# A change to a kernel

A Trainium2 kernel in raw Bass. Each change is traced through the code before it is run; then its result is given, and at the end why.

## The inputs

From the reference program:

~~~python
D_MODEL = 1024
BATCH = 1
SEQ = 256
DEPTH = 2
N_MIXERS = 2
N_RET_LAYERS = (DEPTH + 1) // 2
N_MLA_LAYERS = DEPTH // 2
DN_ALPHA = (2.0 * DEPTH) ** 0.25
DN_BETA = (8.0 * DEPTH) ** -0.25
LN_EPS = 1e-5
ROPE_BASE = 10000.0
RET_HEADS = 4
RET_DK = D_MODEL // RET_HEADS
RET_DV = 2 * RET_DK
RET_HK = RET_HEADS * RET_DK
RET_HV = RET_HEADS * RET_DV
RET_IN = 2 * RET_HK + 2 * RET_HV
RET_CHUNK = 128
MLA_HEADS = 8
MLA_NOPE = 128
MLA_ROPE = 64
MLA_VDIM = 128
MLA_Q_RANK = 384
MLA_KV_RANK = 256
MLA_IN = MLA_Q_RANK + MLA_KV_RANK + MLA_ROPE
MLA_QBLOCK = 128
PEER_HEADS = 8
PEER_NKEYS = 128
PEER_EXPERTS = PEER_NKEYS * PEER_NKEYS
PEER_DKEY = 256
PEER_HALF = PEER_DKEY // 2
PEER_TOPK = 16
PEER_TOKEN_BLOCK = 128
DEPTH_2 = 1
CHUNK = 64
QBLK = 128
MEM_LEN = 256
EPS = 1e-6
POOL_WIDTH = D_MODEL // 4
POOL_GROUPS = 4
POOL_GDIM = POOL_WIDTH // POOL_GROUPS
POOL_WINDOWS = (2, 4, 8, 16)
RWKV_WIDTH = D_MODEL // 4
RWKV_HEAD = 64
RWKV_HEADS = RWKV_WIDTH // RWKV_HEAD
def setup_inputs(seed=0):
    out = dict(first_inputs(seed))
    for name, value in second_inputs(seed + 1).items():
        if name != "x":
            out[name + "_2"] = value
    return out
def setup_inputs(seed=0):
    import zlib
    import numpy as np
    out = dict(_drawn_inputs(seed))
    spreads = {}
    factors = {'ret_gn_g': 8.0,
     'ret_gn_b': 7.889,
     'mla_q_norm': 8.0,
     'mla_kv_norm': 8.0,
     'mix_norm_g_2': 2.836,
     'pool_scale_2': 7.436,
     'rwkv_w2_2': 7.55,
     'rwkv_a0_2': 5.796,
     'rwkv_k_k_2': 6.921,
     'rwkv_k_a_2': 4.163,
     'rwkv_ln_w_2': 8.0,
     'rwkv_ln_b_2': 8.0,
     'diff_q_norm_2': 6.175,
     'diff_k_norm_2': 6.185,
     'diff_lk1_2': 4.37,
     'diff_lk2_2': 4.976,
     'diff_subln_2': 5.862,
     'xa_norm_g_2': 8.0,
     'mem_norm_g_2': 8.0,
     'xa_q_norm_2': 8.0,
     'xa_k_norm_2': 8.0,
     'ffn_norm_g_2': 12.47,
     'ffn_conv_b_2': 17.614}
    for name, (base, spread) in spreads.items():
        noise = np.random.default_rng([zlib.crc32(name.encode()), seed]).standard_normal(out[name].shape)
        drawn = base * np.exp(spread * noise) if base else spread * noise
        out[name] = __import__('jax').numpy.asarray(drawn.astype(out[name].dtype))
    for name, factor in factors.items():
        out[name] = (out[name] * factor).astype(out[name].dtype)
    return out
~~~

## The kernel

This version passes the check below. Parts that the changes do not touch are left out, as marked.

~~~python
from contextlib import ExitStack
import numpy as np
import concourse.bass as bass
from concourse import mybir
F32 = mybir.dt.float32
F32R = mybir.dt.float32r
I32 = mybir.dt.int32
U32 = mybir.dt.uint32
ALU = mybir.AluOpType
ACT = mybir.ActivationFunctionType
AX = mybir.AxisListType.X
P = 128
T = 256
TB = T // P
# ... lines 15 to 52 left out
PHASES = ("retention", "peer0", "mla", "peer1", "mixers", "cross", "ffn")
def rows(name, layer, k_tiles, c0, cols):
    return [(name, layer, k * P, P, ((c0, cols),)) for k in range(k_tiles)]
def weight_plan(phases):
    plan = []
    for phase in phases:
        if phase == "retention":
# ... lines 60 to 76 left out
        if phase == "mixers":
# ... lines 78 to 82 left out
        if phase == "cross":
            for n, w in enumerate(("xa_wk_2", "xa_wv_2", "xa_wq_2", "xa_wo_2")):
                plan.append((w, rows(w, 0, KD, 0, D)))
        if phase == "ffn":
# ... lines 87 to 92 left out
def constants():
# ... lines 94 to 109 left out
    for g, w in enumerate(POOL_WINDOWS):
# ... lines 111 to 114 left out
    before = np.concatenate([s < t, s <= t], 1).astype(np.float32)
# ... lines 116 to 139 left out
class Last:
    def __init__(self, step):
        self.step, self.counts, self.last = step, {}, None
    def next(self):
        return self.mark(self.step)
    def mark(self, sem, by=1):
        n = self.counts.setdefault(id(sem), Count())
        self.last = (sem, n.up(by))
        return sem, by
    def set(self, sem, n):
        self.counts[id(sem)] = Count(n)
        self.last = (sem, n)
# ... lines 152 to 155 left out
        self.of = {}
# ... lines 157 to 161 left out
class Memory:
    def __init__(self, base, start, size):
        self.base, self.at, self.end = base, start, start + size
    def take(self, *dims, parts=P):
        n = int(np.prod(dims))
        assert self.at + n <= self.end, ("SBUF", dims, self.at, self.end)
        v = self.base[0:parts, self.at:self.at + n]
        self.at += n
# ... lines 170 to 173 left out
def bcast(ap, axis, n):
    v = ap.unsqueeze(axis)
    return v.broadcast_to([*v.shape[:axis], n, *v.shape[axis + 1:]])
def build(nc, x, out, phases=PHASES):
    ctx = ExitStack()
    with ctx:
        def sem(name):
            return ctx.enter_context(nc.semaphore(name))
        ARENA = 32768
        LASTING = TB * D + 2 * P + RING * SLOT + 3072 + 3 * T + 640
        sb = ctx.enter_context(nc.sbuf_tensor("sb", [P, LASTING + ARENA], F32))
# ... lines 185 to 189 left out
        pair_at = lasting.at
        pair = lasting.take(3072)
        routes_at = lasting.at
        routes = lasting.take(3, T)
        stats = lasting.take(4, 2, 6)
        mv = lasting.take(2, 2)
        var8 = lasting.take(8, 2)
        rstd = lasting.take(16)
# ... lines 198 to 206 left out
        psum = ctx.enter_context(nc.psum_tensor("psum", [P, 8, BANK], F32))
        def ps(b0, n, parts=P):
            return psum[0:parts, b0:b0 + n, :].rearrange("p a b -> p (a b)")
        ring_loaded = [sem(f"ring_loaded{n}") for n in range(RING)]
        chunks_done = sem("chunks_done")
        psum_for_vec, psum_for_act = sem("psum_for_vec"), sem("psum_for_act")
        vec_served, act_served = sem("vec_served"), sem("act_served")
        vec_for_act, act_for_vec = sem("vec_for_act"), sem("act_for_vec")
        vec_for_pe, act_for_pe = sem("vec_for_pe"), sem("act_for_pe")
        vec_step, act_step = sem("vec_step"), sem("act_step")
        onehots_made, onehots_used = sem("onehots_made"), sem("onehots_used")
        gates_placed, routes_ready = sem("gates_placed"), sem("routes_ready")
# ... lines 219 to 225 stand in the diff
        begin, end, n_chunks = {}, {}, 0
        for key, chunks in plan:
            begin[key] = n_chunks
            n_chunks += len(chunks)
            end[key] = n_chunks
        chunk_size = {begin[key] + i: (k, sum(w for _, w in runs))
                      for key, chunks in plan for i, (_, _, _, k, runs) in enumerate(chunks)}
        hi_count, tile_count, split_count = {}, {}, {}
        for key, chunks in plan:
            if key not in WHOLE:
                mine = tile_count if key.startswith("peer") and key.endswith(("_u", "_v")) else hi_count
                for n in range(begin[key], end[key]):
                    split_count[n] = len(split_count) + 1
                    mine[n] = len(mine) + 1
        def whole(name):
# ... lines 241 to 256 stand in the diff
            if phase == "retention":
                a["qT"], a["kT"] = m.take(8, T), m.take(8, T)
                a["v"], a["g"] = m.take(TB, RET_HV), m.take(TB, RET_HV)
                a["y"] = m.take(TB, RET_HV)
                a["decay"] = m.take(4, TB * T)
                a["s"] = m.take(4, TB, T)
                a["tmp"] = m.take(2, 4, T)
                a["gn"] = m.take(2, RET_HV)
                a["ahead"] = m.take(2, TB * T)
                a["cos"], a["sin"] = m.take(T), m.take(T)
                a["posi"], a["ang"], a["turn"] = m.take(T), m.take(T), m.take(T)
                a["lg"] = m.take(8)
                a["freq"] = m.take(1)
                a["yT"] = a["v"].rearrange("p a b -> p (a b)").rearrange("p (k t) -> p k t", t=T)
                param(phase, a["posi"].bitcast(I32), everywhere(x["positions"][0]))
                param(phase, a["freq"], x["c_ret_freq"])
                param(phase, a["ahead"].rearrange("p a b -> p (a b)"), x["c_ahead"])
                param(phase, a["lg"], everywhere(whole("ret_log1m_decay")))
                param(phase, a["gn"][:, 0, :], everywhere(x["ret_gn_g"][0]))
                param(phase, a["gn"][:, 1, :], everywhere(x["ret_gn_b"][0]))
                norm_params(phase, m.take(2, D), "ln_mix_g", "ln_mix_b", 0)
            if phase.startswith("peer"):
# ... lines 279 to 282 left out
                late = Memory(sb, up.at, 8192)
# ... lines 284 to 293 left out
            if phase == "mla":
# ... lines 295 to 303 left out
                a["gain"] = m.take(Q_RANK + KV_RANK)
                param(phase, a["freq"], x["c_mla_freq"])
                param(phase, a["posi"].bitcast(I32), x["positions_cols"])
                param(phase, a["gain"][:, 0:Q_RANK], everywhere(x["mla_q_norm"][0]))
                param(phase, a["gain"][:, Q_RANK:], everywhere(x["mla_kv_norm"][0]))
                norm_params(phase, m.take(2, D), "ln_mix_g", "ln_mix_b", 1)
            if phase == "mixers":
# ... lines 311 to 316 left out
                late = Memory(sb, m.at, 2048)
                a["alibi"] = m.take(TB, 4, T)
                a["bt"], a["kt"] = late.take(*U, parts=C), late.take(*U, parts=C)
                late = Memory(sb, m.at, 2048)
# ... lines 321 to 324 left out
                a["sq"] = Memory(sb, m.at, D).take(2, 2 * T, parts=C)
# ... lines 326 to 335 left out
                late = Memory(sb, m.at, 2048)
                a["hn"] = m.take(TB, D)
                a["kk2"], a["kx"] = late.take(NH, T, parts=C), late.take(NH, T, parts=C)
                a["d"] = a["kk2"]
                late = Memory(sb, late.at - 2048, 2048)
                a["Tm"], a["TmT"] = late.take(*U, parts=C), late.take(*U, parts=C)
                late = Memory(sb, late.at - 2048, 2048)
                a["o"], a["osq"] = late.take(TB, 4, P), late.take(TB, 4, P)
                late = Memory(sb, m.at, 4112)
                a["z"] = m.take(16, T + 1, parts=C)
                a["lw"], a["L"], a["Pd"], a["Pp"] = (late.take(NH, T, parts=C) for _ in range(4))
                late = Memory(sb, late.at - 4096, 4096)
                a["tm"] = late.take(4, *U, parts=C)
                late, zm_at = Memory(sb, m.at, 4096), m.at
# ... lines 350 to 352 left out
                late = Memory(sb, late.at - 4096, 4096)
                a["rs"] = late.take(2, 8, T, parts=C)
                late = Memory(sb, m.at, 2048)
                a["ar"] = m.take(UN, 2, C, parts=C)
                a["pT"] = late.take(4, TB, T)
                late = Memory(sb, m.at, 4096)
# ... lines 359 to 362 left out
                late = Memory(sb, late.at - 3072, 3072)
# ... lines 364 to 367 left out
                param(phase, a["pool"].rearrange("p a b c -> p (a b c)"), x["c_pool"])
                param(phase, a["masks"], x["c_rwkv"])
                param(phase, a["pool_scale"], x["pool_scale_cols"])
                param(phase, a["pool_w"], x["pool_w_2"][0].rearrange("g c d -> c g d"))
                param(phase, a["w2"], x["rwkv_w2_2"][0])
                param(phase, a["a2"], x["rwkv_a2_2"][0])
                param(phase, a["g2"], x["rwkv_g2_2"][0].rearrange("(s p) c -> p s c", p=C))
                param(phase, a["ln"][:, 0, :], everywhere(x["rwkv_ln_w_2"][0], C))
                param(phase, a["ln"][:, 1, :], everywhere(x["rwkv_ln_b_2"][0], C))
                param(phase, a["channels"], x["channel_cols"])
                for i, name in enumerate(("diff_lq1_2", "diff_lk1_2", "diff_lq2_2", "diff_lk2_2")):
                    param(phase, a["lq"][:, i % 2, i // 2, :], everywhere(x[name][0]))
                param(phase, misc[:, 0:P], everywhere(x["diff_subln_2"][0]))
            if phase == "cross":
                a["mem"], a["mn"], a["hn"] = m.take(TB, D), m.take(TB, D), m.take(TB, D)
# ... lines 383 to 385 left out
                a["gain"] = m.take(2, XD)
                param(phase, a["mem"], x["mem_2"][0].rearrange("(b p) d -> p b d", p=P))
                a["norm"] = a["v"]
                param(phase, a["norm"][:, 0, :], everywhere(x["mem_norm_g_2"][0]))
                param(phase, a["norm"][:, 1, :], everywhere(x["xa_norm_g_2"][0]))
                param(phase, a["gain"][:, 0, :], everywhere(x["xa_k_norm_2"][0]))
                param(phase, a["gain"][:, 1, :], everywhere(x["xa_q_norm_2"][0]))
            if phase == "ffn":
                a["hn"], a["hid"] = m.take(TB, D), m.take(FF_TILES, T)
# ... lines 395 to 399 left out
                param(phase, a["taps_bias"], x["conv_cols"])
        gates_before, experts_before = {}, {}
        for n, phase in enumerate(p for p in phases if p.startswith("peer")):
# ... lines 403 to 407 left out
        def gp_less_j(gp, phase):
            base = gates_before[phase]
            gp.wait_ge(routes_ready, 1 + base // (2 * GROUPS))
            def group(t, upper, half):
                if upper or not isinstance(t, int):
                    gp.wait_ge(j_onehots, t + (base + upper * GROUPS - 1))
                gp.tensor_tensor(less_j[:, half], bcast(iota, 1, 4), bcast(routes[:, 1, bass.ds(t * 4, 4)], 2, P),
                                 ALU.subtract).then_inc(j_less, 1)
# ... lines 416 to 422 left out
        def _(sync):
# ... lines 424 to 430 left out
            def load(n, k, src):
# ... lines 432 to 436 left out
                dst = ring[0:k, n % RING, 0:cols]
                if len(src.shape) == 3:
                    dst = dst.rearrange("p (a b) -> p a b", a=src.shape[1])
                sync.dma_start(dst, src).then_inc(ring_loaded[n % RING], 16)
# ... lines 441 to 453 left out
                    load(n + r, P, src[r])
                with sync.Fori(1, NK // RING) as it:
                    for r in range(RING):
                        sync.wait_ge(chunk_split, it * RING + (split_count[n + r] - RING))
                        sync.dma_start(ring[:, (n + r) % RING, :], src[it * RING + r]).then_inc(ring_loaded[(n + r) % RING], 16)
                n += NK
            sync.wait_ge(phase_done, len(phases))
            for tb in range(TB):
                sync.dma_start(out[0, tb * P:(tb + 1) * P, :], h[:, tb, :]).then_inc(stored, 16)
            sync.wait_ge(stored, 16 * TB)
        @block.gpsimd
        def _(gp):
# ... lines 466 to 475 stand in the diff
            to_pe, act_to_pe = Count(), Count()
            def hold(bs):
                for who, served in banks.served.items():
                    owed = [banks.of[b][1] for b in bs if b in banks.of and banks.of[b][0] is served]
                    if owed:
                        pe.wait_ge(served, max(owed))
            def arrived(n):
                if n in split_count:
                    pe.wait_ge(chunk_split, split_count[n])
                else:
                    pe.wait_ge(ring_loaded[n % RING], 16 * (n // RING + 1))
            def parts(n):
                return ring_hi[:, n % SPLIT, :], ring_lo[:, n % SPLIT, :]
            def passes(o, a, b, first, last):
                for i, (p, q) in enumerate(((0, 0), (0, 1), (1, 0))):
# ... lines 491 to 493 left out
            def panel(key, lhs, form, b0, tiles, fed=None):
                kk = end[key] - begin[key]
                for k in range(kk):
                    if fed is not None and k >= fed and k % 4 == 0:
# ... lines 498 to 529 left out
            def stream_T(n, src=None):
                if src is not None:
                    pe.wait_ge(vec_for_pe, to_pe.up())
                elif n:
                    pe.wait_ge(phase_done, n)
                else:
                    pe.wait_ge(input_loaded, 64)
                src = h if src is None else src
# ... lines 538 to 544 left out
            def pe_retention(a):
                for n, who in enumerate("vvaaaa"):
# ... lines 547 to 586 left out
            def pe_peer(phase, a):
# ... lines 588 to 607 left out
                def hidden(n, split, i, buf, fresh=False):
# ... lines 609 to 612 left out
                    for k in range(KD):
                        for w, (p, q) in enumerate(((0, 0), (0, 1), (1, 0))):
# ... lines 615 to 652 left out
                def output(n, split, i, buf, first=False, last=False):
# ... lines 654 to 656 left out
                    for tb in range(TB):
                        for c in range(2):
                            for w, (p, q) in enumerate(((0, 0), (0, 1), (1, 0))):
# ... lines 660 to 766 left out
            def pe_mixers(a):
# ... lines 768 to 795 left out
                for w, (wt, slot) in enumerate((("w2", 12), ("a2", 13))):
# ... lines 797 to 826 left out
                for w, src in enumerate(("bt", "kt")):
# ... lines 828 to 897 left out
                for c in range(NC_):
# ... lines 899 to 902 left out
                    if c < NC_ - 1:
# ... lines 904 to 906 left out
                        for i, (lhs, rhs) in enumerate(terms):
# ... lines 908 to 953 left out
            def pe_cross(a):
                pe.wait_ge(vec_for_pe, to_pe.up())
                hold(range(4, 8))
                wait_all(transpose_in(lambda k, tb: a["mn"][:, tb, k * P:(k + 1) * P], KD, b0=4))
# ... lines 958 to 966 left out
                stream_T(0, a["hn"])
# ... lines 968 to 1005 left out
            for n, phase in enumerate(phases):
                if phase in ("mixers", "ffn"):
                    stream_T(n, A[phase]["hn"])
                elif phase != "cross":
                    stream_T(n)
                if phase == "retention":
                    pe_retention(A[phase])
                if phase == "mla":
                    pe_mla(A[phase])
                if phase == "mixers":
                    pe_mixers(A[phase])
                if phase == "cross":
                    pe_cross(A[phase])
                if phase == "ffn":
                    pe_ffn(A[phase])
                if phase.startswith("peer"):
                    pe_peer(phase, A[phase])
        @block.vector
        def _(vec):
            own = Last(vec_step)
            psum_v, from_act = Count(), Count()
            def done():
                vec.wait_ge(*own.last)
# ... lines 1029 to 1031 left out
            def lower(slot, part, count, k=P, wide=SLOT):
                vec.tensor_tensor(ring_lo[0:k, part, 0:wide], ring[0:k, slot, 0:wide], ring_hi[0:k, part, 0:wide].bitcast(F32),
                                  ALU.subtract).then_inc(chunk_split, 1)
# ... lines 1035 to 1053 left out
                split_to(end[key] + SPLIT)
                vec.wait_ge(chunks_done, end[key])
            def ln_stream(key, b0, phase):
                flat, norm = h.rearrange("p a b -> p (a b)"), A[phase]["norm"]
                panel_done(key)
                vec.scalar_tensor_tensor(flat, flat, ALPHA, ps(b0, 4), ALU.mult, ALU.add).then_inc(*own.mark(vec_served))
                done()
                for tb in range(TB):
                    for c in range(2):
                        vec.bn_stats(stats[:, 2 * tb + c, 0, :], h[:, tb, c * BANK:(c + 1) * BANK]).then_inc(*own.next())
                done()
                for tb in range(TB):
                    vec.bn_aggr(mv[:, tb, :], stats[:, 2 * tb:2 * tb + 2, 0, :]).then_inc(*own.next())
# ... lines 1067 to 1083 stand in the diff
                vec.tensor_copy(dst.rearrange("p a b -> p (a b)"), ps(b0, 2)).then_inc(*own.mark(vec_served))
            def take_split(hi, lo, b0, nb, wide=None):
                hi, lo = (v.rearrange("p a b -> p (a b)") for v in (hi, lo))
                src = ps(b0, nb)[:, 0:wide or nb * BANK]
                round_to(hi, src).then_inc(*own.next())
                done()
                vec.tensor_tensor(lo, src, hi.bitcast(F32), ALU.subtract).then_inc(*own.mark(vec_served))
                done()
            def feed(key, src, first=0):
                for k in range(first, end[key] - begin[key], 4):
                    if k >= KD:
                        split_to(begin[key] + k - 2)
# ... lines 1096 to 1100 left out
                    vec.tensor_tensor(lo, src[:, k:k + w, :], hi.bitcast(F32), ALU.subtract).then_inc(*own.mark(vec_for_pe))
                    done()
            def take_matrix(dst, b0=0):
                for i in range(2):
                    vec.wait_ge(psum_for_vec, psum_v.up())
                    take_split(dst[:, 0, 4 * i:4 * i + 4, :], dst[:, 1, 4 * i:4 * i + 4, :], b0 + 2 * i, 2)
            def reduced(dst, ang, turn, quarter):
# ... lines 1108 to 1113 left out
                vec.scalar_tensor_tensor(dst, turn, -TWO_PI_HI, ang, ALU.mult, ALU.add).then_inc(*own.next())
                done()
                vec.scalar_tensor_tensor(dst, turn, -TWO_PI_LO, dst, ALU.mult, ALU.add).then_inc(*own.next())
                done()
                if quarter:
                    vec.tensor_scalar(dst, dst, float(np.pi / 2), None, ALU.add).then_inc(*own.next())
                    done()
                vec.tensor_scalar(dst, dst, PI_IN, -PI_IN, ALU.min, ALU.max).then_inc(*own.next())
                done()
            def vec_retention(a, phase):
                split_to(2)
                vec.wait_ge(params_loaded, loads[phase])
# ... lines 1126 to 1142 left out
                cos, sin = bcast(a["cos"], 1, RET_HEADS), bcast(a["sin"], 1, RET_HEADS)
                for w, (dst, b0) in enumerate(((a["qT"], 4), (a["kT"], 0))):
                    panel_done(f"ret_in{w}")
                    src = ps(b0, 4).rearrange("p (h two t) -> p h two t", two=2, t=T)
                    to = dst.rearrange("p (h two) t -> p h two t", two=2)
# ... lines 1148 to 1152 left out
                    vec.tensor_tensor(to[:, :, 0, :], t1, t2, ALU.subtract).then_inc(*own.next())
# ... lines 1154 to 1163 left out
                for tb in range(TB):
# ... lines 1165 to 1171 left out
                    r = rstd[:, 4 * tb:4 * tb + 4]
# ... lines 1173 to 1176 left out
                    for hd in range(RET_HEADS):
                        vec.tensor_scalar(a["y"][:, tb, hd * BANK:(hd + 1) * BANK], ps(4 * tb + hd, 1),
                                          var8[:, 4 * tb + hd, 0:1], r[:, hd:hd + 1], ALU.subtract, ALU.mult).then_inc(*own.next())
                    done()
                    y = a["y"][:, tb, :]
                    vec.tensor_tensor(y, y, a["gn"][:, 0, :], ALU.mult).then_inc(*own.next())
                    done()
                    vec.tensor_tensor(y, y, a["gn"][:, 1, :], ALU.add).then_inc(*own.next())
                    done()
                    vec.tensor_tensor(y, y, a["g"][:, tb, :], ALU.mult).then_inc(*own.mark(vec_served))
                    done()
                for i in range(4):
                    from_psum()
                    if i < 2:
                        take_split(hT[:, 0, 4 * i:4 * i + 4, :], hT[:, 1, 4 * i:4 * i + 4, :], 2 * i, 2)
                    else:
                        vec.tensor_copy(a["yT"][:, 4 * i:4 * i + 4, :].rearrange("p a b -> p (a b)"), ps(2 * i, 2)).then_inc(*served())
# ... lines 1194 to 1200 stand in the diff
                done()
                for tb in range(TB):
                    vec.bn_aggr(mv[:, tb, :], stats[:, 2 * tb:2 * tb + 2, 0, :]).then_inc(*own.next())
                done()
                r = rstd[:, 0:TB]
# ... lines 1206 to 1217 stand in the diff
                flat = h.rearrange("p a b -> p (a b)")
                panel_done(key)
                vec.tensor_tensor(flat, flat, ps(b0, 4), ALU.add).then_inc(*own.mark(vec_served))
                done()
                vec.tensor_copy(misc[:, 511:512], iota[:, 0:1]).then_inc(*own.mark(phase_done))
                done()
            def softmax(src, p, top, total, last):
                rows_ = p.rearrange("p b h k -> p (b h) k")
                vec.tensor_reduce(top, src, AX, ALU.max).then_inc(*own.next())
                done()
                vec.tensor_tensor(rows_, src, bcast(top, 2, T), ALU.subtract).then_inc(*own.mark(vec_for_act))
                vec.wait_ge(act_for_vec, from_act.up())
# ... lines 1230 to 1233 left out
                vec.tensor_tensor(rows_, rows_, bcast(total, 2, T), ALU.mult).then_inc(*last())
# ... lines 1235 to 1245 left out
            def vec_mla(a, phase):
                half = ROPE // 2
                vec.wait_ge(params_loaded, loads[phase])
# ... lines 1249 to 1257 left out
                c, r = a["c"], rstd[:, 0:4]
# ... lines 1259 to 1271 left out
                for tb in range(TB):
                    for i, s in enumerate((slice(0, Q_RANK), slice(Q_RANK, Q_RANK + KV_RANK))):
                        vec.scalar_tensor_tensor(c[:, tb, s], c[:, tb, s], r[:, 2 * i + tb:2 * i + tb + 1], a["gain"][:, s],
                                                 ALU.mult, ALU.mult).then_inc(*own.next())
                def rotate(x1, x2, o1, o2, cos, sin, t):
# ... lines 1277 to 1281 left out
                    vec.tensor_tensor(o1, t[0], t[1], ALU.subtract).then_inc(*own.next())
# ... lines 1283 to 1290 left out
                for i in range(2):
# ... lines 1292 to 1295 left out
                    rotate(q[:, :, :, 0:half], q[:, :, :, half:], to[:, :, :, 0:half], to[:, :, :, half:],
                           bcast(a["cos"], 2, 4), bcast(a["sin"], 2, 4),
# ... lines 1298 to 1305 left out
                    softmax(ps(0, 4).rearrange("p (r k) -> p r k", k=T), a["p"], top8, sum8, served)
                    take_turned(a["pT"].rearrange("p h k t -> p (h k) t")[:, 0:4, :], 4)
                    from_psum()
                    take_split(hT[:, 0, 4 * i:4 * i + 4, :], hT[:, 1, 4 * i:4 * i + 4, :], 0, 2)
                ln_stream("mla_out", 4, phase)
            def vec_mixers(a):
                cols, zm = a["cols"], a["zm"]
                def col(i):
                    return bcast(cols[:, i, :], 2, T)
                def u3(v):
                    return v.rearrange("p h (c t) -> p (h c) t", c=NC_)
                def flat(v):
                    return v.rearrange("p a b -> p (a b)")
# ... lines 1319 to 1324 stand in the diff
                                    a["pool_w"].rearrange("p (g two) c -> p g two c", two=2)[:, :, i, :]).then_inc(*own.next())
                split_to(end["slots1"] + SPLIT)
                vec.wait_ge(act_for_vec, from_act.up())
                done()
                vec.tensor_tensor(zm, a["z"][:, :, 0:T], a["z"][:, :, 1:T + 1], ALU.subtract).then_inc(*own.next())
                more(6, "slots3")
                done()
                vec.tensor_tensor(zm, zm, bcast(a["mu"], 2, T), ALU.mult).then_inc(*own.next())
                more(6, "slots3")
                done()
                vec.tensor_tensor(zm, zm, a["z"][:, :, 1:T + 1], ALU.add).then_inc(*own.mark(vec_for_act))
                split_to(end["pool_in"] + SPLIT)
                done()
# ... lines 1338 to 1340 left out
                vec.tensor_tensor(a["poolT"], ps(2, 1).rearrange("p (i t) -> p i t", t=T), bcast(a["pool_scale"], 2, T),
# ... lines 1342 to 1345 left out
                vec.tensor_tensor(hT[:, 1, 0:2, :], a["poolT"], hT[:, 0, 0:2, :].bitcast(F32), ALU.subtract).then_inc(*own.next())
# ... lines 1347 to 1354 left out
                vec.tensor_tensor(a["Pp"], a["L"], a["lw"], ALU.subtract).then_inc(*own.mark(vec_for_act))
# ... lines 1356 to 1388 left out
                for i, name in enumerate(("mab", "mak")):
                    from_psum()
                    vec.tensor_tensor(a[name], ps(4 * i, 4, C).rearrange("p (u t) -> p u t", u=UN),
                                      bcast(a["masks"][:, 0:2 * C], 1, UN), ALU.mult).then_inc(*served())
                done()
                idc = bcast(ident[0:C, 0:C], 1, UN)
                def units(b0):
                    return ps(b0, 2, C).rearrange("p (u c) -> p u c", u=UN)
                for b in range(LEVELS):
                    vec.tensor_tensor(a["aoff"], a["mab"][:, :, 0:C], bcast(a["masks"][:, (2 + b) * C:(3 + b) * C], 1, UN),
# ... lines 1399 to 1434 left out
                for c in range(NC_ - 1):
                    from_psum()
                    vec.tensor_tensor(a["S"][:, c], ps(2 + c, 1, C)[:, 0:NH * C].rearrange("p (h v) -> p h v", h=NH),
                                      bcast(pend[:, :, c], 2, C), ALU.mult).then_inc(*served())
                from_psum()
                y, ysq, mean, var = a["y"], a["ysq"], rstd[0:C, :], misc[0:C, 288:304]
# ... lines 1441 to 1444 left out
                vec.tensor_tensor(y, units(0), bcast(mean, 2, C), ALU.subtract).then_inc(*own.next())
# ... lines 1446 to 1451 left out
                vec.tensor_tensor(y, y, bcast(var, 2, C), ALU.mult).then_inc(*own.next())
# ... lines 1453 to 1455 left out
                for i, op in enumerate((ALU.mult, ALU.add)):
                    for hd in range(NH):
                        vec.tensor_tensor(y4[:, hd], y4[:, hd], bcast(a["ln"][:, i, hd * C:(hd + 1) * C], 1, NC_), op).then_inc(*own.next())
# ... lines 1459 to 1473 left out
                vec.tensor_tensor(lam[:, 2:3], lam[:, 1:2], lam[:, 0:1], ALU.subtract).then_inc(*own.next())
                done()
                vec.tensor_scalar(lam[:, 2:3], lam[:, 2:3], -LAMBDA_INIT, None, ALU.add).then_inc(*own.next())
                vec.wait_ge(alibi_loaded, 16)
# ... lines 1478 to 1491 left out
                vec.tensor_copy(o, ps(0, 2).rearrange("p (r v) -> p r v", v=P)).then_inc(*own.next())
                done()
                vec.tensor_tensor(osq, o, o, ALU.mult).then_inc(*own.next())
                done()
                vec.tensor_reduce(sum8, osq, AX, ALU.add).then_inc(*own.next())
                done()
                rooted(sum8, 1.0 / P, RMS_EPS)
                vec.tensor_tensor(o, o, bcast(sum8, 2, P), ALU.mult).then_inc(*own.next())
                done()
                vec.scalar_tensor_tensor(o, o, 1.0 - LAMBDA_INIT, bcast(misc[:, 0:P], 1, 8), ALU.mult, ALU.mult).then_inc(*served())
                from_psum()
                take_split(hT[:, 0, 4:8, :], hT[:, 1, 4:8, :], 2, 2)
# ... lines 1504 to 1511 stand in the diff
                    ahead = {"xa_wk_2": "xa_wv_2"}.get(key, key)
                    d8, s8 = (v.rearrange("p b (h e) -> p (b h) e", h=XH) for v in (dst, a["sq"]))
                    vec.tensor_copy(d8, ps(b0, 4).rearrange("p (r e) -> p r e", e=XD)).then_inc(*own.next())
                    more(1, ahead)
                    done()
                    vec.tensor_tensor(s8, d8, d8, ALU.mult).then_inc(*own.next())
                    more(1, ahead)
                    done()
                    vec.tensor_reduce(sum8, s8, AX, ALU.add).then_inc(*own.next())
                    done()
                    rooted(sum8, 1.0 / XD, RMS_EPS)
                    vec.tensor_tensor(d8, d8, bcast(sum8, 2, XD), ALU.mult).then_inc(*own.next())
                    more(1, ahead)
                    done()
                    vec.tensor_tensor(d8, d8, bcast(gain, 1, 8), ALU.mult).then_inc(*served())
                head_norm("xa_wk_2", 0, a["k"], a["gain"][:, 0, :])
                split_to(end["xa_wv_2"] + SPLIT)
                take_turned(a["kT"][:, 0:4, :], 0)
                take_matrix(hT)
                head_norm("xa_wq_2", 4, a["q"], a["gain"][:, 1, :])
                take_turned(a["qT"][:, 0:4, :], 0)
                from_psum()
                softmax(ps(4, 4).rearrange("p (r k) -> p r k", k=T), a["p"], top8, sum8, served)
                take_turned(a["pT"].rearrange("p h k t -> p (h k) t")[:, 0:4, :], 0)
                from_psum()
# ... lines 1537 to 1542 stand in the diff
                    ahead = f"up{min(n + 1, 5)}"
                    v = ps(b0, 4).rearrange("p (i t) -> p i t", t=T)
                    c = a["conv"][:, n % 2]
                    for i in range(w):
                        f = 4 * n + i
                        vec.tensor_scalar(c[:, i, :], v[:, i, :], a["taps"][:, 2, f:f + 1], a["bias"][:, f:f + 1],
                                          ALU.mult, ALU.add).then_inc(*own.next())
                    done()
                    for tap in (1, 0):
                        back = 2 - tap
                        for i in range(w):
                            f = 4 * n + i
                            vec.scalar_tensor_tensor(c[:, i, back:], v[:, i, 0:T - back], a["taps"][:, tap, f:f + 1],
# ... lines 1556 to 1564 left out
            def vec_peer(a, phase):
# ... lines 1566 to 1598 left out
                for tb in range(TB):
# ... lines 1600 to 1606 left out
                    for hd in range(PH):
                        vec.tensor_tensor(c4[:, hd], bcast(v1[:, hd, 0, :], 2, TOPK), bcast(v1[:, hd, 1, :], 1, TOPK),
# ... lines 1609 to 1623 left out
                    for w in range(2):
                        for hd in range(PH):
                            vec.tensor_tensor(sel[:, hd], bcast(abf[:, w, hd, :], 2, TOPK), bcast(iota[:, 0:TOPK], 1, TOPK),
# ... lines 1627 to 1629 left out
                        for hd in range(PH):
                            vec.tensor_tensor(sel[:, hd], sel[:, hd], bcast(i1[:, hd, w, :], 1, TOPK), ALU.mult).then_inc(*own.next())
# ... lines 1632 to 1636 left out
                    vec.tensor_tensor(a["ijg"][:, 2, tb], top, top[:, :, 0:1].broadcast_to([P, PH, TOPK]), ALU.subtract).then_inc(
# ... lines 1638 to 1646 left out
                vec.tensor_tensor(gate, gate, bcast(den, 2, TOPK), ALU.mult).then_inc(*own.mark(vec_for_pe))
# ... lines 1648 to 1659 left out
                def place(t, upper, half):
# ... lines 1661 to 1671 left out
                with vec.Fori(0, HALF // RING - 1) as it:
                    for r in range(RING):
                        lower_tile(n + r, it * RING)
                        place(it * RING + r, 0, r % 2)
                        onehots(it * RING + (r + 2), 0, r % 2)
                for k in range(HALF - RING, HALF):
                    lower_tile(n + k)
                    place(k, 0, k % 2)
                    onehots((k + 2) % GROUPS, (k + 2) // GROUPS, k % 2)
                def weigh(tile, i, buf):
# ... lines 1682 to 1684 left out
                    vec.tensor_tensor(tile_w[:, buf, 1, :], w, tile_w[:, buf, 0, :].bitcast(F32), ALU.subtract).then_inc(weights_ready, 1)
# ... lines 1686 to 1689 left out
                for k in range(2):
                    place(k, 1, k)
# ... lines 1692 to 1697 left out
                with vec.Fori(0, HALF // RING - 1) as it:
                    for r in range(RING):
                        next_tile(it * RING + r, n + r, it * RING, r % 2)
                        place(it * RING + (r + 2), 1, r % 2)
                        onehots(it * RING + (r + 4), 1, r % 2)
                for k in range(HALF - RING, HALF - 2):
                    next_tile(k, n + k, 0, k % 2)
                    place(k + 2, 1, k % 2)
                vec.wait_ge(gates_placed, base + 2 * GROUPS)
                for k in range(HALF - 2, HALF):
                    next_tile(k, n + k, 0, k % 2)
                with vec.Fori(HALF // RING, NK // RING - 1) as it:
                    for r in range(RING):
                        next_tile(it * RING + r, n + r, it * RING, r % 2)
                for k in range(NK - RING, NK - 2):
                    next_tile(k, n + k, 0, k % 2)
                n_split.n = first_v + NK
                own.last = (chunk_split, split_count[first_v + NK - 1])
                ln_stream(phase + "_v", 0, phase)
# ... lines 1717 to 1723 stand in the diff
                    vec_retention(A[phase], phase)
                if phase == "mla":
                    vec_mla(A[phase], phase)
                if phase == "mixers":
                    vec_mixers(A[phase])
                if phase == "cross":
                    vec_cross(A[phase], phase)
                if phase == "ffn":
                    vec_ffn(A[phase])
                if phase.startswith("peer"):
                    vec_peer(A[phase], phase)
        @block.scalar
        def _(act):
            own = Last(act_step)
            psum_a, from_vec = Count(), Count()
            def done():
                act.wait_ge(*own.last)
            for dst, src in [(h[:, tb, :], x["x"][0, tb * P:(tb + 1) * P, :]) for tb in range(TB)] \
# ... lines 1742 to 1747 stand in the diff
                act.wait_ge(psum_for_act, psum_a.up())
                act.activation(dst.rearrange("p a b -> p (a b)"), ps(b0, nb), ACT.Copy).then_inc(*own.mark(act_served))
            def root(v):
                act.wait_ge(vec_for_act, from_vec.up())
                act.activation(v, v, ACT.Sqrt).then_inc(*own.mark(act_for_vec))
            def act_retention(a):
                lg = a["lg"]
                act.activation(lg, lg, ACT.Exp).then_inc(*own.next())
                done()
                act.activation(lg, lg, ACT.Ln, scale=-1.0, bias=1.0).then_inc(*own.mark(act_for_vec))
                act.wait_ge(vec_for_act, from_vec.up())
                act.activation(a["cos"], a["cos"], ACT.Sin).then_inc(*own.next())
# ... lines 1760 to 1763 left out
                for n in range(4):
                    b0 = 4 * ((n + 3) % 2)
                    act.wait_ge(chunks_done, end[f"ret_in{n + 2}"])
                    dst = (a["v"], a["g"])[n // 2][:, :, (n % 2) * 1024:(n % 2 + 1) * 1024]
                    for tb in range(TB):
                        i = act.activation(dst[:, tb, :], ps(b0 + 2 * tb, 2), ACT.Copy if n < 2 else ACT.Silu)
                        i.then_inc(*(own.mark(act_served) if tb else own.next()))
                root(rstd[:, 0:4])
                root(rstd[:, 4:8])
                root(rstd[:, 0:TB])
# ... lines 1774 to 1783 left out
            def act_mla(a):
# ... lines 1785 to 1787 left out
                root(rstd[:, 0:4])
                for key, dst in (("mla_uq", "qnT"), ("mla_ukv", "knT")):
                    for n in range(2):
                        act.wait_ge(chunks_done, end[f"{key}{n}"])
                        act.activation(a[dst][:, 4 * n:4 * n + 4, :].rearrange("p a b -> p (a b)"), ps(4 * (1 - n), 2),
# ... lines 1793 to 1798 left out
                root(rstd[:, 0:TB])
            def act_mixers(a):
                def flat(v):
                    return v.rearrange("p a b -> p (a b)")
                for n in range(4):
# ... lines 1804 to 1806 left out
                    dst = a["z"][:, 8 * n:8 * n + 8, 1:T + 1] if n < 2 else a["qk"][:, n - 2]
                    for side in range(2):
                        act.activation(dst.rearrange("p (s two) t -> p s two t", two=2)[:, :, side, :],
# ... lines 1810 to 1820 left out
                for w, dst in enumerate(("lw", "a")):
                    for hd in range(NH):
                        act.activation(a[dst][:, hd, :], ps(2 * w + hd // 2, 1, C)[:, (hd % 2) * T:(hd % 2 + 1) * T],
# ... lines 1824 to 1836 left out
                for b in range(4):
                    quarter = slice(4 * b * T, 4 * (b + 1) * T)
                    act.activation(flat(a["sq"]), qk[:, quarter], ACT.Square).then_inc(*own.mark(act_for_pe))
                    root(rs[:, quarter])
                for dst, b0 in (("AkV", 0), ("U0", 6), ("X", 4)):
                    act.wait_ge(psum_for_act, psum_a.up())
                    if dst == "AkV":
                        act.dma_start(a["alibi"].rearrange("p a b c -> p (a b c)"), x["c_alibi"]).then_inc(alibi_loaded, 16)
                    act.activation(flat(a[dst]), ps(b0, 2, C), ACT.Copy).then_inc(*own.mark(act_served))
                root(misc[0:C, 288:304])
# ... lines 1847 to 1850 left out
                root(sum8_)
            sum8_ = misc[:, 264:272]
            def act_cross(a):
                root(rstd[:, 0:TB])
                root(rstd[:, 0:TB])
                root(sum8_)
# ... lines 1857 to 1859 left out
                root(sum8_)
# ... lines 1861 to 1867 left out
            def act_peer(a, phase):
                first_u, d0 = begin[phase + "_u"], experts_before[phase]
                def round_tile(n, loaded, read):
                    act.wait_ge(ring_loaded[n % RING], loaded)
# ... lines 1872 to 1913 left out
                        j_group(it * RING + (GROUPS + 4 + r), r % 2)
                with act.Fori(HALF // RING - 1, NK // RING - 1) as it:
                    for r in range(RING):
                        n = first_v + r + SPLIT
                        round_tile(n, it * 16 + 16 * (n // RING + 1), it * RING + (n - 1))
                for n in range(first_v + NK - RING + SPLIT, first_v + NK):
                    round_now(n)
                act.wait_ge(weights_ready, d0 + NK)
                load_params(phase)
                root(rstd[:, 0:TB])
            for n, phase in enumerate(phases):
                if n:
# ... lines 1926 to 1935 stand in the diff
                    act_mla(A[phase])
                if phase == "mixers":
                    act_mixers(A[phase])
                if phase == "cross":
                    act_cross(A[phase])
                if phase == "ffn":
                    act_ffn(A[phase])
                if phase.startswith("peer"):
                    act_peer(A[phase], phase)
def kernel(**inputs):
    import numpy as _np
    import concourse.bacc as _bacc
# ... lines 1948 to 1960 left out
~~~

## The check

Each version is built for the chip and then run in the instruction-level simulator with its race detector on. The run must end, and the outputs must be finite and agree with the reference within bounds. A version can fail by a data race, a semaphore race, a deadlock, NaN or inf, wrong values, a read of memory that it has not written, or a refusal by the build. The simulator fills memory that was never written with NaN and refuses most reads of bytes that still belong to an earlier tile. The race detector takes semaphore waits and drains, with what follows from them, as order. Queue order serves between TensorE's matmuls and transposes, except in the row-tile case below; on another engine it does not order a compute instruction's write after an earlier compute instruction's read, whatever the distance. It also counts as data races, when nothing orders them, two engines on one PSUM bank and 32-partition quadrant, reads included; two matmuls from different row tiles of one tiling mode into one bank and quadrant; and two Pool instructions in which different Q7 cores both read or both write the same 16 partitions, the cores being counted from each operand's start partition. A wait on an engine's compute instruction covers its earlier compute instructions. Most reads of SBUF or PSUM bytes last written under another tensor's name are refused, padding included.

## Change 1, to the kernel above

~~~diff
--- before.py
+++ after.py
@@ -219,7 +219,7 @@
         j_less, j_apart, j_onehots = sem("j_less"), sem("j_apart"), sem("j_onehots")
         gelu_done, weights_hi, weights_ready = sem("gelu_done"), sem("weights_hi"), sem("weights_ready")
         chunk_hi, tile_hi, chunk_split = sem("chunk_hi"), sem("tile_hi"), sem("chunk_split")
-        alibi_loaded = sem("alibi_loaded")
+        alibi_loaded, norm_loaded = sem("alibi_loaded"), sem("norm_loaded")
         input_loaded, params_loaded, phase_done = sem("input_loaded"), sem("params_loaded"), sem("phase_done")
         stored = sem("stored")
         plan = weight_plan(phases)
@@ -241,16 +241,14 @@
             a = x[name]
             dims = "abcdef"[:len(a.shape)]
             return a.rearrange(f"{' '.join(dims)} -> ({' '.join(dims)})")
-        params, A = {}, {}
+        params, norms, A = {}, {}, {}
         def param(phase, dst, src):
             params.setdefault(phase, []).append((dst, src))
         def everywhere(ap, parts=P):
             return ap.partition_broadcast(parts)
         def norm_params(phase, place, g, b, l):
             A[phase]["norm"] = place
-            param(phase, place[:, 0, :], everywhere(x[g][l]))
-            if b is not None:
-                param(phase, place[:, 1, :], everywhere(x[b][l]))
+            norms[phase] = [(place[:, i, :], everywhere(x[name][l])) for i, name in enumerate((g, b)) if name]
         for phase in phases:
             m = arena()
             a = A[phase] = {}
@@ -466,10 +464,11 @@
             for phase in phases:
                 if phase.startswith("peer"):
                     gp_less_j(gp, phase)
-        loads, at = {}, 0
+        loads, norm_loads, at, norms_at = {}, {}, 0, 0
         for phase in phases:
             at += len(params.get(phase, []))
-            loads[phase] = 16 * at
+            norms_at += len(norms.get(phase, []))
+            loads[phase], norm_loads[phase] = 16 * at, 16 * norms_at
         @block.tensor
         def _(pe):
             banks = Banks({"v": vec_served, "a": act_served})
@@ -1067,17 +1066,16 @@
                 done()
                 vec.tensor_scalar(rstd[:, 0:TB], mv[:, :, 1], LN_EPS, None, ALU.add).then_inc(*own.mark(vec_for_act))
                 more(2, key)
+                vec.wait_ge(norm_loaded, norm_loads[phase])
+                for tb in range(TB):
+                    vec.scalar_tensor_tensor(h[:, tb, :], h[:, tb, :], mv[:, tb, 0:1], norm[:, 0, :],
+                                             ALU.subtract, ALU.mult).then_inc(*own.next())
                 vec.wait_ge(act_for_vec, from_act.up())
                 vec.reciprocal(rstd[:, 0:TB], rstd[:, 0:TB]).then_inc(*own.next())
                 done()
-                vec.wait_ge(params_loaded, loads[phase])
                 for tb in range(TB):
-                    vec.tensor_scalar(h[:, tb, :], h[:, tb, :], mv[:, tb, 0:1], rstd[:, tb:tb + 1],
-                                      ALU.subtract, ALU.mult).then_inc(*own.next())
-                done()
-                vec.tensor_tensor(h, h, bcast(norm[:, 0, :], 1, TB), ALU.mult).then_inc(*own.next())
-                done()
-                vec.tensor_tensor(h, h, bcast(norm[:, 1, :], 1, TB), ALU.add).then_inc(*own.mark(phase_done))
+                    vec.scalar_tensor_tensor(h[:, tb, :], h[:, tb, :], rstd[:, tb:tb + 1], norm[:, 1, :],
+                                             ALU.mult, ALU.add).then_inc(*(own.mark(phase_done) if tb else own.next()))
                 done()
             def take_turned(dst, b0):
                 vec.wait_ge(psum_for_vec, psum_v.up())
@@ -1194,7 +1192,7 @@
                 done()
                 feed("ret_out", a["yT"], KD)
                 ln_stream("ret_out", 0, phase)
-            def rms_stream(src, dst, gain, phase):
+            def rms_stream(src, dst, gain, loaded):
                 for tb in range(TB):
                     for c in range(2):
                         vec.bn_stats(stats[:, 2 * tb + c, 0, :], src[:, tb, c * BANK:(c + 1) * BANK]).then_inc(*own.next())
@@ -1206,12 +1204,14 @@
                 vec.tensor_tensor(r, mv[:, :, 0], mv[:, :, 0], ALU.mult).then_inc(*own.next())
                 done()
                 vec.scalar_tensor_tensor(r, r, RMS_EPS, mv[:, :, 1], ALU.add, ALU.add).then_inc(*own.mark(vec_for_act))
+                vec.wait_ge(*loaded)
+                for tb in range(TB):
+                    vec.tensor_tensor(dst[:, tb, :], src[:, tb, :], gain, ALU.mult).then_inc(*own.next())
                 vec.wait_ge(act_for_vec, from_act.up())
                 vec.reciprocal(r, r).then_inc(*own.next())
                 done()
-                vec.wait_ge(params_loaded, loads[phase])
                 for tb in range(TB):
-                    vec.scalar_tensor_tensor(dst[:, tb, :], src[:, tb, :], rstd[:, tb:tb + 1], gain, ALU.mult, ALU.mult).then_inc(
+                    vec.tensor_scalar(dst[:, tb, :], dst[:, tb, :], rstd[:, tb:tb + 1], None, ALU.mult).then_inc(
                         *(own.mark(vec_for_pe) if tb == TB - 1 else own.next()))
                 done()
             def add_stream(key, b0):
@@ -1319,6 +1319,7 @@
                 vec.memset(a["z"][:, :, 0:1], 0.0).then_inc(*own.next())
                 vec.memset(a["ones"], 1.0).then_inc(*own.next())
                 vec.memset(a["pool_pairs"], 0.0).then_inc(*own.next())
+                vec.wait_ge(params_loaded, loads["mixers"])
                 done()
                 for i in range(2):
                     vec.tensor_copy(a["pool_pairs"].rearrange("p (g two) s c -> p g two s c", two=2)[:, :, i, i, :],
@@ -1504,8 +1505,8 @@
                 add_stream("mix_out", 4)
             def vec_cross(a, phase):
                 vec.wait_ge(params_loaded, loads[phase])
-                rms_stream(a["mem"], a["mn"], a["norm"][:, 0, :], phase)
-                rms_stream(h, a["hn"], a["norm"][:, 1, :], phase)
+                rms_stream(a["mem"], a["mn"], a["norm"][:, 0, :], (params_loaded, loads[phase]))
+                rms_stream(h, a["hn"], a["norm"][:, 1, :], (params_loaded, loads[phase]))
                 take_matrix(hT, 4)
                 def head_norm(key, b0, dst, gain):
                     panel_done(key)
@@ -1537,6 +1538,7 @@
                 take_split(hT[:, 0], hT[:, 1], 4, 4)
                 add_stream("xa_wo_2", 0)
             def vec_ffn(a):
+                vec.wait_ge(params_loaded, loads["ffn"])
                 for n in range(6):
                     b0, w = 4 * ((n + 1) % 2), min(4, FF_TILES - 4 * n)
                     panel_done(f"up{n}")
@@ -1717,7 +1719,7 @@
             vec.wait_ge(input_loaded, 64)
             for n, phase in enumerate(phases):
                 if phase in ("mixers", "ffn"):
-                    rms_stream(h, A[phase]["hn"], A[phase]["norm"][:, 0, :], phase)
+                    rms_stream(h, A[phase]["hn"], A[phase]["norm"][:, 0, :], (norm_loaded, norm_loads[phase]))
                 if phase != "cross":
                     take_matrix(hT)
                 if phase == "retention":
@@ -1742,6 +1744,8 @@
                     + [(ident, x["c_ident"]), (iota, x["c_iota"])]:
                 act.dma_start(dst, src).then_inc(input_loaded, 16)
             def load_params(phase):
+                for dst, src in norms.get(phase, []):
+                    act.dma_start(dst, src).then_inc(norm_loaded, 16)
                 for dst, src in params.get(phase, []):
                     act.dma_start(dst, src).then_inc(params_loaded, 16)
             def copy_turned(dst, b0, nb=2):
@@ -1926,10 +1930,10 @@
                     act.wait_ge(phase_done, n)
                 if not phase.startswith("peer"):
                     load_params(phase)
-                    if phase in ("retention", "mixers", "cross", "ffn"):
+                    if phase in ("mixers", "ffn"):
+                        root(rstd[:, 0:TB])
+                    if phase in ("retention", "mixers"):
                         act.wait_ge(params_loaded, loads[phase])
-                if phase in ("mixers", "ffn"):
-                    root(rstd[:, 0:TB])
                 if phase == "retention":
                     act_retention(A[phase])
                 if phase == "mla":
~~~

### Trace

1. Hunks in order.
 - New semaphore `norm_loaded`.
 - New dict `norms`. `norm_params` puts gain and bias there instead of in `params`.
 - `norm_loads[phase]` is a running total at 16 per DMA, beside `loads`.
 - `ln_stream`: `params_loaded` wait replaced by `norm_loaded`; three passes over `h` become two, the first placed before the wait for the root.
 - `rms_stream`: new argument `loaded`; gain multiply into `dst` before the root, scaling by `rstd` after it.
 - `vec_mixers` and `vec_ffn`: new `params_loaded` waits.
 - `vec_cross` passes `(params_loaded, loads[phase])`; the phase loop passes `norm_loaded`.
 - Scalar queue: `load_params` issues norms first. In mixers and ffn `root` precedes any params wait, and that wait goes away for cross and ffn.

2. Norm list. For `("ln_mix_g","ln_mix_b")` the comprehension gives i=0 and i=1 into `place[:, 0, :]` and `place[:, 1, :]`, the old destinations. A `None` bias is skipped by `if name`. The order g, b holds, so the indices used in `ln_stream` (0 multiply, 1 add) match.

3. Counts of `norm_loaded`. Retention has two entries: wait 32. If the hidden peer lines call `norm_params` with a pair, peer0 is 64, mla 96, peer1 128. Mixers adds one (144), cross none (144, never waited), ffn 160. Can a later DMA meet an earlier wait? The Trainium skill's DMA page warns that two in-flight transfers on one semaphore make intermediate values meaningless. Every wait here asks for the full total issued so far. The next phase's norms are issued only after `act.wait_ge(phase_done, n)`, which the Vector engine raises after its own norm wait. For a peer phase `load_params` comes after `act.wait_ge(weights_ready, d0 + NK)`, still later. Intermediate values are never used.

4. Counts of `params_loaded`. Retention, mla and cross wait in their Vector functions; mixers and ffn through the two added lines. Do norms still add to `loads`? No: `loads` counts only `params`, and only those DMAs increment it. A next phase's params start after `phase_done`, so each wait sees its own total. Peer lost its wait in `ln_stream`; lines 284 to 293 are left out, so whether peer has other params cannot be read.

5. `ln_stream` by hand. `bn_aggr` writes `mv`; the context `done()` follows; `rstd = var + eps` is marked `vec_for_act`; `more(2, key)` runs. For tb=0 and 1: `h = (h - mean) * g`. It reads `mv`, complete by that `done()`. It writes `h`, whose earlier readers, `bn_stats`, completed at a `done()` before `bn_aggr`. Does the second pass read `h` with no order after the first? Queue order would not do: the Vector page says its pipeline flush does not make a same-engine read-after-write safe. Between them stand `reciprocal` with `own.next()` and `done()`. That waits on the reciprocal's increment, which is later than both multiplies, and a wait covers earlier instructions. Ordered.

6. Second pass: `(h * rstd) + norm[:, 1]`. Algebraically (h-mean)·g·rstd+b, the old value up to rounding. tb=0 uses `own.next()`, tb=1 `own.mark(phase_done)`: one increment per phase, as before. A reader on `phase_done` also gets tb=0. Operands are SBUF fp32, scalars `[P,1]`, shapes [128,1024]; legal on Vector.

7. Does the early pass collide with the root? Scalar touches only `rstd[:, 0:TB]`; the pass touches `h`, `mv` and `norm`. Disjoint. Could norm wait and root form a cycle? Scalar issues norm DMAs before `root(rstd[:, 0:TB])` in all phases, and in peer `load_params(phase)` immediately precedes it. Nothing there needs the Vector instruction that waits. No cycle.

8. `rms_stream`. The sum `r` is marked `vec_for_act`, then wait, then `dst = src * gain` for two blocks. `reciprocal`, `done()`, then `dst` times `rstd` in place. The same reciprocal wait orders dst write before dst read. The last instruction carries `vec_for_pe`, once, so the Tensor count stays.

9. `dst` is now written before `act_for_vec`. Who could still use those bytes from the previous phase? In mixers `hn` is arena memory used by peer1. `ln_stream` begins with `panel_done(key)`, containing `vec.wait_ge(chunks_done, end[key])`, so the Tensor engine's last panel is finished. Vector's own accesses are covered by the final `done()`. Scalar's peer work was consumed through the weights, and the norm DMA was issued only after `phase_done`. For ffn, `add_stream` ends likewise. Any param DMA still in flight targets other bytes: a param sharing bytes with `hn` would have been overwritten by the old `hn` write before use.

10. Mixers with late params. Vector memsets `z` column 0, `ones`, `pool_pairs`, then `vec.wait_ge(params_loaded, loads["mixers"])`, then copies `pool_w`. Are memset bytes a param target? Such a param would have been zeroed before, since it landed earlier; `pool_pairs` is distinct from `pool_w`, being filled from it. `mu`, masks and `pool_scale` are read after the wait. `stream_T` uses only `hn` and `ident`.

11. Tensor reads of `w2`, `a2`, `g2`, `pool`: no params wait of its own is printed. Their partner operands come from `zm` or, for `pool`, from `pv`, made by Vector after its wait or by Scalar after `act.wait_ge(params_loaded, loads[phase])`, kept for mixers. The matmul lines themselves are left out; the printed waits close it.

12. Cross. `vec.wait_ge(params_loaded, loads[phase])` opens `vec_cross`, so `mem`, `norm` and `gain` have landed. `norm` shares `a["v"]`: both gain reads precede `take_matrix(hT, 4)`, which the key and value panels need, so `v` is overwritten later. Scalar's first acts are roots of `rstd` and `sum8_`, none a param.

13. Ffn. `taps` and `bias` are read in `vec_ffn` after the added wait. `act_ffn` is left out; the taps are printed as Vector operands, and what Scalar consumes is Vector's conv output.

14. Retention: Scalar still waits for params before `Exp` on `lg`; `norm` is read only at `ln_stream`, behind 32. In mla `vec_mla` waits for its params and norms wait later; a norm region must survive to the phase's end, so a later landing hits nothing live.

15. Weighing. No printed line leaves an access unordered. The riskiest new access is the second pass over `h` in `ln_stream`, closed by `done()` after `reciprocal`; next, params landing late in mixers, closed by the added Vector wait and the kept Scalar wait. Residual risk sits in the left-out mixers, ffn and peer lines. The forecast is a pass.

Verdict before the run: it passes the check (chance of passing: 87 in 100).

### Result

The version passed the check.

## Why change 1 passed

A near version failed with a data race:

~~~text
RaceCondition: Single-core race (core 0)
READ(sb) without proper synchronization with prior op WRITE(sb) that updates params_loaded to 224, but this READ only waited on params_loaded >= 160. The prior op is SDMA packets on HWDGE queue of Activation (qActDynamicHW) engines 0,1,2,3,4,5,6,7,8,9,10,11,12,13,14,15 (#26 on engine 0).
Prior Instruction I-14691 : ACT DMACopy out=[dt.float32@sb_set+22658:[[43648, 64], [64, 4], [1, 64]]] in=[dt.float32@in_pool_w_2_set:[[64, 64], [4096, 4], [1, 64]]] queue=qActDynamicHW mode=Copy oob_is_err=True cce_op=AluOpType.bypass single_packet=False ant_dge_precooked=False  update:S[params_loaded]+=16
[cut]
~~~

From that version to this one:

~~~diff
--- before.py
+++ after.py
@@ -1320,4 +1320,5 @@
                 vec.memset(a["ones"], 1.0).then_inc(*own.next())
                 vec.memset(a["pool_pairs"], 0.0).then_inc(*own.next())
+                vec.wait_ge(params_loaded, loads["mixers"])
                 done()
                 for i in range(2):
@@ -1538,4 +1539,5 @@
                 add_stream("xa_wo_2", 0)
             def vec_ffn(a):
+                vec.wait_ge(params_loaded, loads["ffn"])
                 for n in range(6):
                     b0, w = 4 * ((n + 1) % 2), min(4, FF_TILES - 4 * n)
~~~

The weak place is the start of `vec_mixers`. `rms_stream` used to wait for `loads[phase]` on `params_loaded` before the Vector engine went on. Now the phase loop hands it `(norm_loaded, norm_loads[phase])`, so nothing there says that the mixers parameters have landed. Scalar still waits for them, but only after its root, so the root's increment carries no such order. The Vector engine's next wait on Scalar stands after the copies that read `a["pool_w"]`. The line that keeps them right is `vec.wait_ge(params_loaded, loads["mixers"])`.

The near version lacks it. Its message names the `pool_w_2` DMA as the write, bringing `params_loaded` to 224, and a read that waited only for 160. The printed calls give six loads in retention (96) and four in mla (160). `pool_w` is the fourth in mixers: 160 + 64 = 224. The reader is likely the `pool_pairs` copy, since the message as printed names no reading instruction.

The rule comes from the message: a read has to be ordered after the DMA that writes its bytes, here by a wait that covers the DMA's increment. The Trainium skill's DMA page agrees that only the full count shows the data has landed.

The other added wait guards the same gap for `taps` and `bias` in `vec_ffn`. Removing it alone is not run.

On a chip. No chip run of this version is shown, and a pass in the simulator leaves that open.

The trace in hindsight. The forecast was right. Step 10 decided it: it places the new wait between the memsets and the copies that read `pool_w`. Step 15 ranked the second pass over `h` first and this place second; `done()` after the reciprocal does close the former.



Step 4 left open whether the peer phases have other parameters. The message's 160 equals 16 × (6 + 4), retention plus mla, which leaves none for peer0, and its 224 adds only the four mixers loads up to `pool_w`, which leaves none for peer1. Steps 11 and 13, and the peer counts in step 3, rested on left-out lines. Step 9's claim on Scalar's peer work was partly inferred. The pass supports them in the simulator only.

To carry over. When a change moves some DMAs to their own semaphore and a shared helper then waits on that one, list every later read of the buffers still counted on the old semaphore and find, on the reading engine or on an engine whose later increment it waits for, a wait for their full count before the first read.
